# A change to a kernel

A Trainium2 kernel in raw Bass. Each change is traced through the code before it is run; then its result is given, and at the end why.

## The inputs

From the reference program:

~~~python
D_MODEL = 1024
BATCH = 1
SEQ = 256
DEPTH = 1
CHUNK = 64
D_MIX = D_MODEL
D_SSM = D_MIX // 2
D_ATT = D_MIX - D_SSM
SSM_GROUP = 16
N_SSM_GROUPS = D_SSM // SSM_GROUP
SSM_STATE = 64
HEAD_DIM = 64
N_HEADS = D_ATT // HEAD_DIM
LEFT_CHUNKS = 8
BAND = (LEFT_CHUNKS + 1) * CHUNK
MAX_REL = 128
D_FF = -(-8 * D_MODEL // (3 * 256)) * 256
D_IN = D_SSM + 3 * D_ATT
EPS = 1e-6
DT_MIN = 1e-3
DT_MAX = 1e-1
SB_HEADS = 8
DIL_GROUPS = ((128, 1), (512, 4), (2048, 16))
DIL_HEADS_PER_GROUP = 4
N_DIL_GROUPS = len(DIL_GROUPS)
DIL_HEADS = DIL_HEADS_PER_GROUP * N_DIL_GROUPS
SB_WIDTH = SB_HEADS * HEAD_DIM
DIL_WIDTH = DIL_HEADS * HEAD_DIM
DIL_OUT_WIDTH = DIL_HEADS_PER_GROUP * HEAD_DIM
IN_COLS = 3 * SB_WIDTH + 3 * DIL_WIDTH + 2 * D_MODEL
Q_BLOCK = 128
ROPE_THETA = 10000.0
PEER_HEADS = 8
PEER_NKEYS = 128
PEER_EXPERTS = PEER_NKEYS * PEER_NKEYS
PEER_QDIM = 256
PEER_HALF = PEER_QDIM // 2
PEER_TOPK = 16
PEER_TOKEN_CHUNK = 128
N_MOD = 6
_drawn_inputs = setup_inputs
def setup_inputs(seed=0):
    out = dict(first_inputs(seed))
    for name, value in second_inputs(seed + 1).items():
        if name != "x":
            out[name + "_2"] = value
    return out
def setup_inputs(seed=0):
    import zlib
    import numpy as np
    out = dict(_drawn_inputs(seed))
    spreads = {}
    factors = {'ssm_lam_re': 8.0,
     'ssm_b_glu': 8.0,
     'b_ada_2': 5.93,
     'g_mix_2': 8.0,
     'g_ffn_2': 6.362,
     'g_final_2': 2.849}
    for name, (base, spread) in spreads.items():
        noise = np.random.default_rng([zlib.crc32(name.encode()), seed]).standard_normal(out[name].shape)
        drawn = base * np.exp(spread * noise) if base else spread * noise
        out[name] = __import__('jax').numpy.asarray(drawn.astype(out[name].dtype))
    for name, factor in factors.items():
        out[name] = (out[name] * factor).astype(out[name].dtype)
    return out
~~~

## The kernel

This version passes the check below. Parts that the changes do not touch are left out, as marked.

~~~python
from contextlib import ExitStack
import concourse.bass as bass
from concourse import mybir
F32 = mybir.dt.float32
U32 = mybir.dt.uint32
I32 = mybir.dt.int32
ALU = mybir.AluOpType
ACT = mybir.ActivationFunctionType
AX = mybir.AxisListType.X
P = 128
D = 1024
SEQ = 256
NT = SEQ // P
KD = D // P
DFF = 2816
NFF = DFF // 256
GROUPS, STATE, GCH = 32, 64, 16
NST = GROUPS * STATE // P
HD = 64
HEADS = 8
DIL = 3
DIL_HEADS = 4
PEER_HEADS = 8
TOPK = 16
EPS = 1e-6
NEG = -1e30
SCALE = HD ** -0.5
RING = 6
UNIT = 2048
NU, NV = 8, 8
LAG = 8
ND = 16
U_IN, U_GLU, U_OUT, U_FF = 0, 8, 9, 13
U_IN2 = U_FF + 3 * NFF
U_GATES, U_SBO, U_DILO, U_OUT2, U_PQ = U_IN2 + 15, U_IN2 + 23, U_IN2 + 25, U_IN2 + 26, U_IN2 + 30
UNITS = U_PQ + 8
V_GMIX, V_GFFN, V_GSSM, V_GATT, V_D, V_BGLU, V_GMIX2, V_C, V_LRE, V_LIM, V_LDT = 0, 8, 16, 20, 24, 28, 32, 40, 48, 64, 80
NVEC = 96
C_ID, C_REV, C_TRI, C_ONE, C_MASK1, C_NEGM, C_BIAS, C_DM0, C_DM1, C_COS, C_SIN, C_IOTA = (
    0, 128, 256, 384, 512, 1024, 1408, 1792, 2176, 2944, 3072, 3200)
NCONST = 3216
def build(nc, x, consts, vecs, weights, sub_keys, ssm_b, ssm_c, rel_ext, g_final1, w_ada, b_ada, g_ffn2, g_final2,
          peer_u, peer_v, out, dbg=None):
    with ExitStack() as ctx:
        def sem(name):
            return ctx.enter_context(nc.semaphore(name))
        arena = ctx.enter_context(nc.sbuf_tensor("arena", [P, 53100], F32))
        psum = ctx.enter_context(nc.psum_tensor("psum", [P, 8, 512], F32))
        top = [0]
        def take(words, at=None):
            a = top[0] if at is None else at
            if at is None:
                top[0] += words
            assert a + words <= 53100, (a, words)
            return arena[:, a:a + words]
        cst = take(NCONST)
# ... lines 57 to 59 left out
        ring = take(RING * UNIT).rearrange("p (r w) -> p r w", r=RING)
# ... lines 61 to 65 left out
        ident = cst[:, C_ID:C_ID + P]
# ... lines 67 to 78 left out
        Z = take(8192, o).rearrange("p (j r t) -> p j r t", j=NST, r=2); zo = o; o += 8192
# ... lines 80 to 82 left out
        TB = hT.rearrange("p k s -> p (k s)")
        T1v = lambda c: arena[:, zo + 8192 + 256 * c:zo + 8192 + 256 * (c + 1)]
        BZ = take(1024, o).rearrange("p (c r m) -> p c r m", c=4, r=2); o += 1024
        CT = take(1024, o).rearrange("p (j r m) -> p j r m", j=NST, r=2); o += 1024
        CP = take(1024, o).rearrange("p (j r m) -> p j r m", j=NST, r=2); o += 1024
# ... lines 88 to 93 left out
        HB = take(2048, o).rearrange("p (h m) -> p h m", h=HEADS); o += 2048
# ... lines 95 to 100 left out
        E = take(8192, ada_at).rearrange("p (j r t) -> p j r t", j=NST, r=2)
# ... lines 102 to 132 left out
        xn3 = take(2048, o - 3072).rearrange("p (t d) -> p t d", t=NT)
        sba = take(768, o).rearrange("p (b n) -> p b n", b=2); o += 768
        sbl = take(768, o).rearrange("p (b n) -> p b n", b=2); o += 768
        S2 = take(1536, o).rearrange("p (b n) -> p b n", b=2); o += 1536
        PT2 = take(1536, o).rearrange("p (b n) -> p b n", b=2); o += 1536
        tmp2 = S2[:, 0, 0:512]
        rows = take(4096, ada_at).rearrange("p (v d) -> p v d", v=4)
        aa = ada_at + 4096
        osbT = take(1024, aa).rearrange("p (c s) -> p c s", c=4)
        odT = take(512, aa + 1024).rearrange("p (c s) -> p c s", c=2)
        merT = take(2048, aa + 1536).rearrange("p (c s) -> p c s", c=KD)
        gffn2r = take(1024, aa + 3584)
        gfin2r = take(1024, aa + 4608)
        o = ph
        h2 = take(2048, o).rearrange("p (t d) -> p t d", t=NT); o += 2048
        sub = take(16 * 256, o); o += 16 * 256
        qpT = take(4096, o).rearrange("p (c s) -> p c s", c=16); o += 4096
        U = [take(D, aa + D * b) for b in range(4)] + [take(D, o + D * b) for b in range(4)]; o += 4 * D
        V = [take(D, o + D * b) for b in range(6)] + [cst[:, C_MASK1 + D * b:C_MASK1 + D * (b + 1)] for b in range(2)]; o += 6 * D
        keys = cst[:, C_MASK1:C_MASK1 + UNIT].rearrange("p (c n) -> p c n", c=16)
        norm_junk = take(D, o - D)
        zeros = take(512, o); o += 512
        stg = take(512, o).rearrange("p (b n) -> p b n", b=2); o += 512
        stop = take(64, o).rearrange("p (b q k) -> p b q k", b=2, q=2); o += 64
        itop = take(64, o).bitcast(U32).rearrange("p (b q k) -> p b q k", b=2, q=2); o += 64
        itopf = take(32, o).rearrange("p (q k) -> p q k", q=2); o += 32
        cand = take(256, o); o += 256
        best = take(16, o); o += 16
        pos = take(16, o).bitcast(U32); o += 16
        ij = take(32, o).bitcast(U32).rearrange("p (q k) -> p q k", q=2); o += 32
        ijf = take(32, o).rearrange("p (q k) -> p q k", q=2); o += 32
        oh = take(512, o).rearrange("p (q k i) -> p q k i", q=2, k=TOPK); o += 512
        e12 = take(32, o).rearrange("p (q k) -> p q k", q=2); o += 32
        expert = take(32, o).bitcast(U32).rearrange("p (b k) -> p b k", b=2); o += 32
        gate = take(32, o).rearrange("p (b k) -> p b k", b=2); o += 32
        gexp = take(16, o); o += 16
        gnb, gsum, grs = take(1, o), take(1, o + 1), take(1, o + 2); o += 4
        dots = take(32, o).rearrange("p (b k) -> p b k", b=2); o += 32
        gel = take(32, o).rearrange("p (b k) -> p b k", b=2); o += 32
        diag = rows[:, 0:2, :].rearrange("p v d -> p (v d)").rearrange("p (b m) -> p b m", b=ND)
        fin = qpT[:, 0:4, :].rearrange("p c s -> p (c s)")
# ... lines 174 to 176 left out
        units_used = sem("units_used")
# ... lines 178 to 208 left out
        sub_ready, sub_out, keys_in = sem("sub_ready"), sem("sub_out"), sem("keys_in")
# ... lines 210 to 213 left out
        v_in = [sem(f"v_in{b}") for b in range(NV)]
        u_used = sem("u_used")
        v_used = sem("v_used")
        gelued, diag_ready, tile_done, acc_out = (
            sem(n) for n in ("gelued", "diag_ready", "tile_done", "acc_out"))
        zeros_ready = sem("zeros_ready")
# ... lines 220 to 222 left out
        def stepper(eng, own):
            counts = {}
            def mark(ins, s=own, loop=None):
                ins.then_inc(s, 1)
                counts[s.name] = counts.get(s.name, 0) + 1
                return counts[s.name]
            def step(ins, s=own):
                eng.wait_ge(s, mark(ins, s))
            return mark, step
        @block.sync
        def _(sp):
            sp.dma_start(xres, x.rearrange("(t p) d -> p t d", p=P)).then_inc(x_in, 16)
            sp.dma_start(vec, vecs).then_inc(vec_in, 16)
            sp.dma_start(cst[:, 0:C_MASK1], consts[:, 0:C_MASK1]).then_inc(c_in, 16)
            for s in range(RING):
                sp.dma_start(ring[:, s, :], weights[s]).then_inc(unit_in[s], 16)
                if s == 1:
                    sp.dma_start(cst[:, C_MASK1:], consts[:, C_MASK1:]).then_inc(masks_in, 16)
            rounds = (UNITS - RING) // RING
            with sp.Fori(0, rounds) as i:
                for s in range(RING):
                    sp.wait_ge(units_used, i * RING + s + 1)
                    sp.dma_start(ring[:, s, :], weights[bass.ds((i + 1) * RING + s, 1)].rearrange("a p w -> (a p) w")
                                 ).then_inc(unit_in[s], 16)
            for n in range(RING * (rounds + 1), UNITS):
                sp.wait_ge(units_used, n - RING + 1)
                sp.dma_start(ring[:, n % RING, :], weights[n]).then_inc(unit_in[n % RING], 16)
            for t in range(NT):
                sp.wait_ge(acc_out, t + 1)
                sp.dma_start(out[t * P:(t + 1) * P, :], xres[:, t, :]).then_inc(out_done, 16)
            sp.wait_ge(out_done, 16 * NT)
            if dbg is not None:
                sp.dma_start(dbg, arena[:, :]).then_inc(out_done, 16)
                sp.wait_ge(out_done, 16 * (NT + 1))
        @block.gpsimd
        def _(pool):
# ... lines 259 to 283 left out
                               ).then_inc(ada_in, 16)
            pool.wait_ge(mod_ready, 9)
            pool.wait_ge(rows_out, 8)
            pool.dma_start(gffn2r, g_ffn2.partition_broadcast(P)).then_inc(rows_in, 16)
            pool.dma_start(gfin2r, g_final2.partition_broadcast(P)).then_inc(rows_in, 16)
            pool.wait_ge(dmasked, 8)
            pool.dma_start(cst[:, C_MASK1:C_MASK1 + UNIT], sub_keys).then_inc(keys_in, 16)
            pool.wait_ge(peer_go, 1)
            def gather(table, buf, used, ahead, arrived, b, k, n, read=None):
                turn = pool.to_reg(n + ahead)
                pool.wait_ge(peer_go, 1)
                pool.wait_ge(used, turn)
                pool.indirect_dma_start(buf, None, table, bass.IndirectOffsetOnAxis(ap=expert[:, b, k:k + 1], axis=0),
                                        engine_sem=read).then_inc(arrived, 16)
            def row_u(b, k, n):
                gather(peer_u, U[k % NU], u_used, 1, u_in[k % NU], b, k, n)
            def row_v(b, k, n):
                if k == 6:
                    pool.wait_ge(sub_out, 8)
                gather(peer_v, V[k % NV], v_used, ND - NV + 1, v_in[k % NV], b, k, n, idx_read if k == TOPK - 1 else None)
            def head(b, m, last=False):
                for k in range(TOPK):
                    row_v(b, k, m * TOPK + k)
                    if k < TOPK - LAG:
                        row_u(b, k + LAG, m * TOPK + (k + LAG))
                    elif not last:
                        if k == TOPK - LAG:
                            following = pool.to_reg(m + 2)
                            pool.wait_ge(peer_go, 1)
                            pool.wait_ge(routed, following)
                        row_u(1 - b, k + LAG - TOPK, m * TOPK + (k + LAG))
            pool.wait_ge(routed, 1)
            for k in range(LAG):
                row_u(0, k, k)
            with pool.Fori(0, NT * PEER_HEADS // 2 - 1) as i:
                head(0, i * 2)
                head(1, i * 2 + 1)
# ... lines 321 to 323 left out
        def _(pe):
            mm = nc.tensor.matmul
            def unit(n, i=None, per=1):
                value = 16 * (n // RING + 1)
                pe.wait_ge(unit_in[n % RING], value if i is None else i * (16 * per) + value)
                return ring[:, n % RING, :]
            def turn(src, want, tiles=range(NT)):
                for t in tiles:
                    pe.wait_ge(xn_ready, want + t + 1)
                    for k in range(KD):
                        ins = nc.tensor.transpose(
                            psum[:, 4 + k // 2, (k % 2) * 256 + t * P:(k % 2) * 256 + (t + 1) * P],
                            src[:, t, k * P:(k + 1) * P], ident)
                        if k % 2 == 1 and t == tiles[-1]:
                            ins.then_inc(turned, 1)
            def have_hT(n):
                pe.wait_ge(hT_act, 4 * n)
                pe.wait_ge(hT_dve, 4 * n)
            def block_T(banks, lo, hi, src, lo_t=0, hi_t=SEQ):
                for c in range(4):
                    for k in range(KD):
                        w = (lo if k < 4 else hi).rearrange("p (k n) -> p k n", k=4)
                        ins = mm(psum[:, banks + c // 2, (c % 2) * 256 + lo_t:(c % 2) * 256 + hi_t],
                                 w[:, k % 4, c * P:(c + 1) * P], src[:, k, lo_t:hi_t], start=k == 0, stop=k == KD - 1)
                return ins
            def block_N(banks, lo, hi, src, tiles=range(NT)):
                for t in tiles:
                    for k in range(KD):
                        w = (lo if k < 4 else hi).rearrange("p (k n) -> p k n", k=4)
                        ins = mm(psum[:, banks + t, :], src[:, k, t * P:(t + 1) * P], w[:, k % 4, :],
                                 start=k == 0, stop=k == KD - 1)
                return ins
# ... lines 356 to 359 left out
            def bu(q):
                if q < 2:
                    pe.wait_ge(hT_act, 4); pe.wait_ge(hT_dve, 4)
                else:
                    pe.wait_ge(bu_used, q - 1)
                for j in (2 * q, 2 * q + 1):
                    r = 32 * (j % 4)
                    for ri in range(2):
                        ins = mm(psum[:, 4 + j % 4, ri * 256:ri * 256 + 256], BZ[r:r + 32, j // 4, ri, :],
                                 uT[r:r + 32, j // 4, :], start=True, stop=True)
                ins.then_inc(bu_ready, 1)
            for b in range(4):
# ... lines 372 to 374 left out
                if b == 3:
                    block_N(2, lo, hi, hT, tiles=(0,))
                    bu(2)
                    bu(3)
                    block_N(2, lo, hi, hT, tiles=(1,)).then_inc(units_used, 2)
                else:
                    block_T(2 * (b % 2), lo, hi, hT).then_inc(units_used, 2)
                if b == 0:
                    pe.wait_ge(proj_out, 2)
# ... lines 384 to 390 left out
            def scores(h):
                r, c = 64 * (h % 2), h // 2
                if h >= 2:
                    pe.wait_ge(masked, h - 1)
                bank = psum[:, h % 2, :].rearrange("p (t k) -> p t k", t=2)
                for t in range(NT):
                    mm(bank[:, t, :], qT[r:r + 64, c, t * P:(t + 1) * P], kT[r:r + 64, c, :], start=True, stop=False)
                    if t == 0:
                        mm(bank[:, 0, 0:P], rev, HB[:, h, P:2 * P], start=False, stop=True)
                    else:
                        ins = mm(bank[:, 1, :], rev, HB[:, h, :], start=False, stop=True)
                ins.then_inc(sc_ready, 1)
            def turn_probs(h):
                pe.wait_ge(probs_n, h + 1)
                if h >= 2:
                    pe.wait_ge(pT_out, h - 1)
                for n, (t, k) in enumerate(((0, 0), (1, 0), (1, 1))):
                    ins = nc.tensor.transpose(psum[:, 2 + h % 2, n * P:(n + 1) * P], S1s[h % 3][:, t, k * P:(k + 1) * P], ident)
                ins.then_inc(pT_ready, 1)
            def values(h):
                pe.wait_ge(pT_out, h + 1)
                if h % 2 == 0 and h >= 4:
                    pe.wait_ge(o_out, h // 2 - 1)
                dst = psum[64 * (h % 2):64 * (h % 2) + 64, 4 + (h // 2) % 2, :]
                mm(dst[:, 0:256], vN[:, 0, h * HD:(h + 1) * HD], PT1[:, h % 2, 0:256], start=True, stop=False)
                mm(dst[:, P:256], vN[:, 1, h * HD:(h + 1) * HD], PT1[:, h % 2, 256:384],
                   start=False, stop=True).then_inc(o_ready, 1)
            def read_states(q):
                pe.wait_ge(states_ready, q + 1)
                for j in (2 * q, 2 * q + 1):
                    c, r = j // 4, 32 * (j % 4)
                    dst = psum[r:r + 32, 6 + c // 2, (c % 2) * 256:(c % 2) * 256 + 256]
                    for ri in range(2):
                        ins = mm(dst, CP[:, j, ri, :], Z[:, j, ri, :], start=ri == 0, stop=ri == 1)
                return ins
# ... lines 426 to 436 left out
            def channel_sums(br, n):
                pe.wait_ge(sqr_ready, n)
                for k in range(4):
                    ins = mm(psum[:, 4 + n - 1, 0:256], ones, sqr[:, 4 * br + k, :], start=k == 0, stop=k == 3)
                ins.then_inc(csum_ready, 1)
# ... lines 442 to 445 left out
            for c in range(4):
                for k in range(4):
                    ins = mm(psum[:, 6 + c // 2, (c % 2) * 256:(c % 2) * 256 + 256], glu[:, k, c * P:(c + 1) * P],
                             gy[:, k, :], start=k == 0, stop=k == 3)
            ins.then_inc(units_used, 1)
            def out_half(t, b, half):
                w = unit(U_OUT + 2 * b + half).rearrange("p (k n) -> p k n", k=4)
                for k in range(4):
                    ins = mm(psum[:, 2 * t + b, :], mixT[:, 4 * half + k, t * P:(t + 1) * P], w[:, k, :],
                             start=half == 1 and k == 0, stop=half == 0 and k == 3, skip_group_check=True)
                return ins
# ... lines 457 to 465 left out
            out_half(1, 0, 0)
            out_half(1, 1, 0).then_inc(units_used, 4)
            turn(xn2, 2)
            have_hT(2)
            def gate_up(par, n, f, i=None):
                g, u = unit(n, i), unit(n + 1, i)
                if f >= 2:
                    pe.wait_ge(act_ready, f - 1 if i is None else i * 2 + (f - 1))
                for which, w in enumerate((g, u)):
                    w = w.rearrange("p (k n) -> p k n", k=KD)
                    for s in range(2):
                        for k in range(KD):
                            ins = mm(psum[:, 4 + 2 * par + which, s * 256:s * 256 + 256], w[:, k, s * P:(s + 1) * P],
                                     hT[:, k, :], start=k == 0, stop=k == KD - 1)
                ins.then_inc(units_used, 2)
            def down(par, n, f, i=None):
                w = unit(n, i).rearrange("p (s n) -> p s n", s=2)
                pe.wait_ge(act_ready, f + 1 if i is None else i * 2 + (f + 1))
                first, last = (f == 0), (i is None and f == NFF - 1)
                for s in range(2):
                    for t in range(NT):
                        for b in range(2):
                            ins = mm(psum[:, 2 * t + b, :], actT[:, par, s, t * P:(t + 1) * P], w[:, s, b * 512:(b + 1) * 512],
                                     start=first and s == 0, stop=last and s == 1, skip_group_check=True)
                ins.then_inc(units_used, 1)
            gate_up(0, U_FF, 0)
            gate_up(1, U_FF + 2, 1)
# ... lines 493 to 505 left out
            for n in range(8):
# ... lines 507 to 509 left out
                mm(psum[:, bank, :], ones, ada_acc[:, 2048 + n * 512:2048 + (n + 1) * 512],
                   start=True, stop=True).then_inc(mod_ready, 1)
            pe.wait_ge(modc_out, 1)
            pe.wait_ge(rows_out, 8)
# ... lines 514 to 516 left out
            for b in range(8):
                if b >= 2:
                    pe.wait_ge(proj_out, 8 + 2 * (b - 1))
                if b == 7:
                    w = unit(n).rearrange("p (k n) -> p k n", k=KD)
                    for t in range(NT):
                        for k in range(KD):
                            ins = mm(psum[:, 2 * (b % 2) + t, 0:256], hT[:, k, t * P:(t + 1) * P], w[:, k, :],
                                     start=k == 0, stop=k == KD - 1)
                    ins.then_inc(units_used, 1)
                    n += 1
                    continue
                lo, hi = unit(n), unit(n + 1)
                (block_T if b < 2 else block_N)(2 * (b % 2), lo, hi, hT).then_inc(units_used, 2)
                n += 2
            for c in range(12):
# ... lines 533 to 542 left out
            def gate_chunk(m):
# ... lines 544 to 557 left out
                if c == 3:
                    ins.then_inc(units_used, 2)
            pe.wait_ge(proj_out, 8 + 16)
            def logits(h, bank, stop):
                r, c = 64 * (h % 2), h // 2
                mm(psum[:, bank, 0:256], kTs[r:r + 64, c, 0:P], qTs[r:r + 64, c, :], start=True, stop=stop)
                if not stop:
                    mm(psum[:, bank, 0:256], tri, sbl[:, h % 2, 0:256], start=False, stop=False)
                    mm(psum[:, bank, P:256], ones, sbl[:, h % 2, 256:384], start=False, stop=True)
                ins = mm(psum[:, bank, 256:384], kTs[r:r + 64, c, P:256], qTs[r:r + 64, c, P:256], start=True, stop=stop)
                if not stop:
                    ins = mm(psum[:, bank, 256:384], tri, sbl[:, h % 2, 256:384], start=False, stop=True)
                return ins
            for h in range(HEADS + 2):
                if h < HEADS:
                    if h >= 2:
                        pe.wait_ge(l_ready, h - 1)
                    logits(h, h % 2, True).then_inc(z_ready, 1)
                    gate_chunk(h)
                if 1 <= h <= HEADS:
                    g = h - 1
                    pe.wait_ge(l_ready, g + 1)
                    if g >= 2:
                        pe.wait_ge(ex_ready, g - 1)
                    logits(g, 2 + g % 2, False).then_inc(cum_ready, 1)
                if h >= 2:
                    g = h - 2
# ... lines 585 to 591 left out
                    mm(dst[:, P:256], vsb[:, 1, g * HD:(g + 1) * HD], sba[:, g % 2, 256:384],
                       start=False, stop=True).then_inc(sbo_ready, 1)
            def dunit(n):
                return n % NT, n // NT
# ... lines 596 to 609 left out
            def dturn(n):
                t, i = dunit(n)
                pe.wait_ge(dprobs_n, n + 1)
                if n == 0:
                    pe.wait_ge(sbo_out, 4)
                if n >= 1:
                    pe.wait_ge(dpT_out, n)
                for m in range(DIL * (t + 1)):
                    ins = nc.tensor.transpose(psum[:, 4 + m // 4, (m % 4) * P:(m % 4 + 1) * P],
                                              S2[:, n % 2, m * P:(m + 1) * P], ident)
                ins.then_inc(dpT_ready, 1)
            def dvalues(n):
                t, i = dunit(n)
                pe.wait_ge(dpT_out, n + 1)
                if n == 0:
                    pe.wait_ge(gates_left, 4)
                dst = psum[64 * (i % 2):64 * (i % 2) + 64, 6 + (i // 2) % 2, t * P:(t + 1) * P]
                for m in range(DIL * (t + 1)):
                    g, st = m // (t + 1), m % (t + 1)
                    hd = g * DIL_HEADS + i
                    ins = mm(dst, vd[:, st, hd * HD:(hd + 1) * HD], PT2[:, n % 2, m * P:(m + 1) * P],
                             start=m == 0, stop=m == DIL * (t + 1) - 1)
                ins.then_inc(do_ready, 1)
# ... lines 633 to 643 left out
            for c in range(KD):
                if c >= 4:
                    pe.wait_ge(mer_ready, c - 3)
                ws = wsb[c // 4].rearrange("p (k n) -> p k n", k=4)
                for k in range(4):
                    ins = mm(psum[:, c % 4, 0:256], ws[:, k, (c % 4) * P:(c % 4 + 1) * P], osbT[:, k, :], start=k == 0, stop=k == 3)
                if c == 4 or c == KD - 1:
                    ins.then_inc(units_used, 1)
                for k in range(2):
                    ins = mm(psum[:, c % 4, 256:512], wdl[:, k, c * P:(c + 1) * P], odT[:, k, :], start=k == 0, stop=k == 1)
                ins.then_inc(br_ready, 1)
            pe.wait_ge(mer_ready, KD)
            for t in range(NT):
                for b in range(2):
                    ins = block_N(2 * t + b - t, unit(U_OUT2 + 2 * b), unit(U_OUT2 + 2 * b + 1), merT, tiles=(t,))
                    if t == 0:
                        ins.then_inc(*((units_used, 1) if b == 0 else (out2_ready, 1)))
                    else:
                        ins.then_inc(units_used, 2)
            def sub_scores(n, bank):
                t, g = n // 4, n % 4
                for c in range(4):
                    ins = mm(psum[:, bank, c * P:(c + 1) * P], qpT[:, 4 * g + c, t * P:(t + 1) * P],
                             keys[:, 4 * g + c, :], start=True, stop=True)
                ins.then_inc(sub_ready, 1)
            lo, hi = unit(U_PQ), unit(U_PQ + 1)
            turn(h2, 6, tiles=(0,))
            pe.wait_ge(hT_act, 12 + 4)
            block_T(0, lo, hi, hT, 0, P).then_inc(first_ready, 1)
            turn(h2, 6, tiles=(1,))
            pe.wait_ge(keys_in, 16)
            pe.wait_ge(proj_out, 24 + 2)
            sub_scores(0, 3)
            pe.wait_ge(hT_act, 12 + 8)
            block_T(0, lo, hi, hT, P, SEQ).then_inc(units_used, 2)
            for b in range(1, 4):
                if b == 1:
                    pe.wait_ge(sub_out, 1)
                else:
                    pe.wait_ge(proj_out, 24 + 2 * b)
                lo, hi = unit(U_PQ + 2 * b), unit(U_PQ + 2 * b + 1)
                block_T(2 * (b % 2), lo, hi, hT).then_inc(units_used, 2)
            pe.wait_ge(proj_out, 24 + 10)
            for n in range(1, 8):
                if n >= 5:
                    pe.wait_ge(sub_out, n - 3)
                sub_scores(n, 4 + n % 4)
            for t in range(NT):
                acc = 2 * t
                pe.wait_ge(zeros_ready, 1)
                for b in range(2):
                    mm(psum[:, acc + b, :], ident, zeros, start=True, stop=False, skip_group_check=True)
                with pe.Fori(0, PEER_HEADS // 2) as i:
                    for b in range(2):
                        for k in range(TOPK):
                            v = k % NV
                            uses = (t * PEER_HEADS + b) * (TOPK // NV) + k // NV + 1
                            pe.wait_ge(v_in[v], i * (2 * TOPK // NV * 16) + 16 * uses)
                            if k % 4 == 0:
                                pe.wait_ge(diag_ready, i * 8 + (t * PEER_HEADS + b) * 4 + k // 4 + 1)
                            for c in range(2):
                                ins = mm(psum[:, acc + c, :], diag[:, k % ND, :], V[v][:, c * 512:(c + 1) * 512],
                                         start=False, stop=False, skip_group_check=True)
                            ins.then_inc(v_used, 1)
                for c in range(2):
                    ins = mm(psum[:, acc + c, :], ident, zeros, start=False, stop=True, skip_group_check=True)
                ins.then_inc(tile_done, 1)
        @block.scalar
        def _(act):
            mark, step = stepper(act, act_step)
            A = nc.scalar.activation
            def root(n, src, dst):
                act.wait_ge(var_ready, n)
                mark(A(dst, src, ACT.Sqrt), sqrt_ready)
            def out_of_turn(n, scale, bias):
                for k in (0, 1, 4, 5):
                    act.wait_ge(turned, 4 * n + k // 2 + 1)
                    mark(A(hT[:, k, :], psum[:, 4 + k // 2, (k % 2) * 256:(k % 2) * 256 + 256], ACT.Identity, scale=scale(k), bias=bias(k)), hT_act)
            root(1, var, sq)
            act.wait_ge(vec_in, 16)
            out_of_turn(0, lambda k: vec[:, V_GMIX + k:V_GMIX + k + 1], lambda k: 0.0)
            act.wait_ge(trig_in, 1)
            mark(A(coef[3], coef[1], ACT.Sin), trig_out)
            mark(A(coef[2], coef[4], ACT.Sin), trig_out)
            def pair_out(done, banks, dst, scale=1.0, func=ACT.Copy, width=512):
                act.wait_ge(units_used, done)
                for t in range(2):
                    mark(A(dst(t), psum[:, banks + t, 0:width], func, scale=scale), proj_out)
            def cols(dst, at=0):
                return lambda t: dst[:, at + 2 * t:at + 2 * t + 2, :].rearrange("p c s -> p (c s)")
# ... lines 734 to 737 left out
            def exponentials(h):
                act.wait_ge(masked, h + 1)
                for t in range(NT):
                    n = 2 * (h % 3) + t
                    mark(A(S1s[h % 3][:, t, :], S1s[h % 3][:, t, :], ACT.Exp, bias=nmx3[:, n:n + 1],
                           accum_out=sum3[:, n:n + 1]), probs)
# ... lines 744 to 761 left out
            for c in range(4):
                act.wait_ge(yd_ready, c + 1)
                mark(A(gy[:, c, :], T1v(c), ACT.Gelu_apprx_tanh), gy_ready)
            act.wait_ge(units_used, U_GLU + 1)
            for c in range(4):
                mark(A(sg[:, c, :], psum[:, 6 + c // 2, (c % 2) * 256:(c % 2) * 256 + 256], ACT.Sigmoid,
# ... lines 768 to 775 left out
            def gate_out(par, done, f, i=None):
                act.wait_ge(units_used, done if i is None else i * 6 + done)
                if f >= 2:
                    act.wait_ge(act_ready, f - 1 if i is None else i * 2 + (f - 1))
                A(silu[:, par, :], psum[:, 4 + 2 * par, :], ACT.Silu).then_inc(silu_ready, 1)
            gate_out(0, U_FF + 2, 0)
# ... lines 782 to 799 left out
            for b in range(3):
                act.wait_ge(units_used, d + 8 + 2 * b)
                for t in range(NT):
                    src, dst = psum[:, 2 * ((3 + b) % 2) + t, :], qkd[:, t, b * 512:(b + 1) * 512]
# ... lines 804 to 810 left out
            def gates_out(p):
                if p % 2 == 0:
                    act.wait_ge(gate_ready, p // 2 + 1)
                else:
                    act.wait_ge(units_used, U_GATES + p + 1)
                mark(A(gT[:, 2 * p:2 * p + 2, :].rearrange("p c s -> p (c s)"), psum[:, 6 + p % 2 if p < 4 else 1, :], ACT.Copy), gates_left)
            for c in range(6):
# ... lines 818 to 864 left out
            def turned_tile(t):
                for b in range(4):
                    act.wait_ge(turned, 12 + 4 * t + b + 1)
                    src = psum[:, 4 + b, :].rearrange("p (c s) -> p c s", c=2)[:, :, t * P:(t + 1) * P]
                    mark(A(hT[:, 2 * b:2 * b + 2, t * P:(t + 1) * P], src, ACT.Copy), hT_act)
            def queries_out(b):
                pair_out(U_PQ + 2 * b + 2, 2 * (b % 2), cols(qpT, 4 * b))
            def scores_out(n, bank):
                act.wait_ge(sub_ready, n + 1)
                mark(A(sub[:, n * 512:(n + 1) * 512], psum[:, bank, :], ACT.Copy), sub_out)
            def stage(b, m):
                A(stg[:, b, :], sub[:, bass.ds(m * 256, 256)], ACT.Copy).then_inc(staged, 1)
            def gates(m):
                act.wait_ge(best_ready, m + 1)
                A(gexp[:, :], best[:, :], ACT.Exp, bias=gnb[:, :], accum_out=gsum[:, :]).then_inc(gexp_ready, 1)
            def gelus(b, m, quarters):
                for q in quarters:
                    act.wait_ge(u_used, m * TOPK + (4 * q + 4 + NU))
                    A(gel[:, b, 4 * q:4 * q + 4], dots[:, b, 4 * q:4 * q + 4], ACT.Gelu_apprx_tanh).then_inc(gelued, 1)
            def head(b, m, gate=True, more=True):
                gelus(b, m, (0, 1))
                if gate:
                    gates(m + 1)
                if more:
                    stage(1 - b, m + 3)
                gelus(b, m, (2, 3))
# ... lines 891 to 894 left out
            for b in range(2):
                src = psum[:, b, :].rearrange("p (c s) -> p c s", c=2)[:, :, 0:P]
                mark(A(qpT[:, 2 * b:2 * b + 2, 0:P], src, ACT.Copy), proj_out)
            scores_out(0, 3)
            act.wait_ge(sub_out, 1)
            stage(0, 0)
            turned_tile(1)
            stage(1, 1)
            act.wait_ge(units_used, U_PQ + 2)
            for b in range(2):
                src = psum[:, b, :].rearrange("p (c s) -> p c s", c=2)[:, :, P:SEQ]
                mark(A(qpT[:, 2 * b:2 * b + 2, P:SEQ], src, ACT.Copy), proj_out)
            gates(0)
            queries_out(1)
            gelus(0, 0, (0,))
            gelus(0, 0, (1,))
            queries_out(2)
            gates(1)
            queries_out(3)
            for n in range(1, 8):
                scores_out(n, 4 + n % 4)
            act.wait_ge(sub_out, 8)
            stage(0, 2)
            stage(1, 3)
            gelus(0, 0, (2, 3))
            head(1, 1)
            with act.Fori(0, 5) as i:
                head(0, i * 2 + 2)
                head(1, i * 2 + 3)
            head(0, 12)
            head(1, 13, more=False)
            head(0, 14, more=False)
            root(10, var, sq)
            head(1, 15, gate=False, more=False)
            root(11, var, sq)
        @block.vector
        def _(dve):
            mark, step = stepper(dve, dve_step)
            TT, TS = nc.vector.tensor_tensor, nc.vector.tensor_scalar
            STT = nc.vector.scalar_tensor_tensor
            roots = [0]
            def root(v, s, y, t):
                roots[0] += 1
                dve.wait_ge(sqrt_ready, roots[0])
                step(nc.vector.reciprocal(y, s))
                step(TT(t, y, y, ALU.mult))
                step(TT(t, t, v, ALU.mult))
                step(TS(t, t, -0.5, 1.5, ALU.mult, ALU.add))
                step(TT(y, y, t, ALU.mult))
            def norm(tiles=(0, 1), junk_at=None):
                lo, hi = tiles[0], tiles[-1] + 1
                for t in tiles:
                    step(nc.vector.tensor_tensor_reduce(out=junk_at, in0=xres[:, t, :], in1=xres[:, t, :], scale=1.0,
                                                        scalar=0.0, op0=ALU.mult, op1=ALU.add, accum_out=ssq[:, t:t + 1]))
                step(TS(var, ssq, 1.0 / D, EPS, ALU.mult, ALU.add), var_ready)
                root(var, sq, rstd, nt1)
            def hT_out(n, scale, bias=None):
                for k in (2, 3, 6, 7):
                    dve.wait_ge(turned, 4 * n + k // 2 + 1)
                    src = psum[:, 4 + k // 2, (k % 2) * 256:(k % 2) * 256 + 256]
                    if bias is None:
                        ins = TS(hT[:, k, :], src, scale(k), None, ALU.mult)
                    else:
                        ins = TS(hT[:, k, :], src, scale(k), bias(k), ALU.mult, ALU.add)
                    mark(ins, hT_dve)
# ... lines 960 to 967 left out
            MAGIC = 1.5 * 2.0 ** 23
            def exp_exact(dst, src):
                step(TS(n_, src, 1.4426950408889634, MAGIC, ALU.mult, ALU.add))
                step(TS(n_, n_, MAGIC, None, ALU.subtract))
                step(TS(n_, n_, -126.0, 127.0, ALU.max, ALU.min))
                step(STT(out=t_, in0=n_, scalar=-0.693359375, in1=src, op0=ALU.mult, op1=ALU.add))
                step(STT(out=t_, in0=n_, scalar=2.12194440e-4, in1=t_, op0=ALU.mult, op1=ALU.add))
                step(TS(p_, t_, 1.0 / 5040, None, ALU.mult))
                for c in (720.0, 120.0, 24.0, 6.0, 2.0, 1.0):
                    step(STT(out=p_, in0=p_, scalar=1.0 / c, in1=t_, op0=ALU.add, op1=ALU.mult))
                step(TS(t_.bitcast(I32), n_, 127.0, 2.0 ** 23, ALU.add, ALU.mult))
                step(STT(out=dst, in0=p_, scalar=1.0, in1=t_, op0=ALU.add, op1=ALU.mult))
# ... lines 980 to 1036 left out
            def e_pair(q, ri):
                return E[:, 2 * q:2 * q + 2, ri, :].unsqueeze(2).to_broadcast([P, 2, 2, SEQ])
# ... lines 1039 to 1046 left out
            def states(q):
                dve.wait_ge(turned_back, q + 1)
                for j in (2 * q, 2 * q + 1):
                    for ri in range(2):
                        ins = nc.vector.tensor_tensor_scan(Z[:, j, ri, :], r_[:, j:j + 1].to_broadcast([P, SEQ]), Z[:, j, ri, :],
                                                           0.0, ALU.mult, ALU.add)
                        (step if j % 2 and ri else mark)(ins)
                if q >= 2:
                    dve.wait_ge(states_ready, q - 1)
                z = Z[:, 2 * q:2 * q + 2, :, :]
                mark(TT(T1s[q % 2], z, e_pair(q, 0), ALU.mult))
                mark(TT(T2s[1][q % 2], z, e_pair(q, 1), ALU.mult), forward)
            def mask(h):
                b = h % 3
                dve.wait_ge(sc_ready, h + 1)
                if h == 1:
                    dve.wait_ge(turned_back, 8)
                if h >= 3:
                    dve.wait_ge(pT_ready, h - 2)
                step(TT(S1s[b], psum[:, h % 2, :].rearrange("p (t k) -> p t k", t=2), mask1, ALU.add))
                step(nc.vector.reduce_max(mx3[:, 2 * b:2 * b + 2], S1s[b], AX))
                step(TS(nmx3[:, 2 * b:2 * b + 2], mx3[:, 2 * b:2 * b + 2], -1.0, None, ALU.mult), masked)
            def normalise(h):
                b = h % 3
                dve.wait_ge(probs, 2 * h + 2)
                step(nc.vector.reciprocal(rs3[:, 2 * b:2 * b + 2], sum3[:, 2 * b:2 * b + 2]))
                mark(TS(S1s[b][:, 0, :], S1s[b][:, 0, :], rs3[:, 2 * b:2 * b + 1], None, ALU.mult))
                step(TS(S1s[b][:, 1, :], S1s[b][:, 1, :], rs3[:, 2 * b + 1:2 * b + 2], None, ALU.mult), probs_n)
# ... lines 1075 to 1083 left out
            def branch_norm(br, n):
                half = slice(256 * (n - 1), 256 * n)
                root(cv[:, half], cq[:, half], cy[:, half], ct[:, half])
                for c in range(4 * br, 4 * br + 4):
                    g = vec[:, V_GSSM + c:V_GSSM + c + 1]
                    mark(STT(out=mixT[:, c, :], in0=mixT[:, c, :], scalar=g, in1=cy[:, half], op0=ALU.mult, op1=ALU.mult), mix_ready)
            def branch_var(n):
                dve.wait_ge(csum_ready, n)
                step(TS(cv[:, 256 * (n - 1):256 * n], psum[:, 3 + n, 0:256], 1.0 / 512, EPS, ALU.mult, ALU.add), var_ready)
# ... lines 1093 to 1114 left out
            def window(w, i=None):
                at = w if i is None else i * 2 + w
                dve.wait_ge(ada_in, 16 * (w + 1) if i is None else i * 32 + 16 * (w + 1))
                dst = ada_acc[:, bass.ds(at * 512, 512)] if i is not None else ada_acc[:, w * 512:(w + 1) * 512]
                for k in range(KD):
                    ins = STT(out=dst, in0=ada_slot[:, k, :], scalar=siluc[:, k:k + 1], in1=dst, op0=ALU.mult, op1=ALU.add)
                    if k < KD - 1:
                        ins.then_inc(ada_order, 1)
                        n = w * (KD - 1) + k + 1
                        dve.wait_ge(ada_order, n if i is None else i * (2 * (KD - 1)) + n)
                    else:
                        ins.then_inc(ada_used, 1)
            def act_out(par, f, i=None):
                dve.wait_ge(silu_ready, f + 1 if i is None else i * 2 + f + 1)
                if f >= 2:
                    done = U_FF + 5 + 3 * (f - 2)
                    dve.wait_ge(units_used, done if i is None else i * 6 + done)
                TT(actT[:, par, :, :].rearrange("p f s -> p (f s)"), silu[:, par, :], psum[:, 5 + 2 * par, :],
                   ALU.mult).then_inc(act_ready, 1)
# ... lines 1134 to 1137 left out
            with dve.Fori(0, 4) as i:
# ... lines 1139 to 1141 left out
                window(5, i)
            dve.wait_ge(units_used, U_FF + 3 * NFF)
            for t in range(NT):
                for b in range(2):
# ... lines 1146 to 1206 left out
            for t in range(NT):
                for b in range(2):
                    if (t, b) == (0, 1):
                        dve.wait_ge(out2_ready, 1)
                    else:
                        dve.wait_ge(units_used, U_OUT2 + (0 if t == 0 else 2 * b + 2))
                    cs_ = slice(b * 512, (b + 1) * 512)
                    step(TT(tmp2, psum[:, 2 * t + b, :], rows[:, 0, cs_], ALU.mult))
# ... lines 1215 to 1218 left out
            LOW = -3.4e38
            def route(b, m):
                def s(ins):
                    dve.drain()
# ... lines 1223 to 1257 left out
            def dots_of(b, m, t, q):
                for k in range(4 * q, 4 * q + 4):
                    u = k % NU
                    dve.wait_ge(u_in[u], m * (TOPK // NU * 16) + 16 * (k // NU + 1))
                    nc.vector.tensor_tensor_reduce(out=U[u], in0=U[u], in1=h2[:, t, :], scale=1.0, scalar=0.0,
                                                   op0=ALU.mult, op1=ALU.add, accum_out=dots[:, b, k:k + 1]).then_inc(u_used, 1)
            def weigh(b, m, q):
                dve.wait_ge(gelued, m * 4 + q + 1)
                for k in range(4 * q, 4 * q + 4):
                    dve.wait_ge(v_used, m * TOPK + k + 1)
                    ins = TS(diag[:, k % ND, :], ident, gel[:, b, k:k + 1], gate[:, b, k:k + 1], ALU.mult, ALU.mult)
                ins.then_inc(diag_ready, 1)
            def head(b, m, t, more=True):
                dots_of(b, m, t, 0)
                dots_of(b, m, t, 1)
                weigh(b, m, 0)
                if more:
                    dve.wait_ge(idx_read, m + 1)
                    route(1 - b, m + 1)
                dots_of(b, m, t, 2)
                weigh(b, m, 1)
                dots_of(b, m, t, 3)
                weigh(b, m, 2)
                weigh(b, m, 3)
            for _ in range(NU):
                step(nc.vector.memset(junk, 0.0), u_used)
            for _ in range(ND):
                step(nc.vector.memset(junk, 0.0), v_used)
            step(nc.vector.memset(junk, 0.0), idx_read)
            step(nc.vector.memset(junk, 0.0), peer_go)
            def finish(t):
                dve.wait_ge(tile_done, t + 1)
                for c in range(2):
                    cs_ = slice(c * 512, (c + 1) * 512)
                    step(TT(fin[:, cs_], psum[:, 2 * t + c, :], rows[:, 3, cs_], ALU.mult))
                step(TT(xres[:, t, :], xres[:, t, :], fin, ALU.add))
                norm((t,), junk_at=fin)
                step(STT(out=xres[:, t, :], in0=xres[:, t, :], scalar=rstd[:, t:t + 1], in1=gfin2r, op0=ALU.mult, op1=ALU.mult), acc_out)
            route(0, 0)
            with dve.Fori(0, PEER_HEADS // 2) as i:
                head(0, i * 2, 0)
                head(1, i * 2 + 1, 0)
            with dve.Fori(0, PEER_HEADS // 2 - 1) as i:
                head(0, i * 2 + 8, 1)
                head(1, i * 2 + 9, 1)
            head(0, 14, 1)
            finish(0)
            head(1, 15, 1, more=False)
            finish(1)
def shape_constants(np):
    f = np.float32
    c = np.zeros((P, NCONST), f)
    i = np.arange(P)
# ... lines 1311 to 1317 left out
    before = (i[:, None] < i[None, :])
# ... lines 1319 to 1337 left out
    def add(w):
        assert w.shape[0] == P and w[0].size == UNIT, w.shape
        units.append(w.reshape(P, UNIT))
    def chunked(w):
        return w.reshape(w.shape[0] // P, P, w.shape[1]).transpose(1, 0, 2)
    def columns(w, lo):
        w = chunked(w)
        for k in range(0, w.shape[1], 4):
            add(w[:, k:k + 4, lo:lo + 512])
# ... lines 1347 to 1374 left out
def kernel(**inputs):
# ... lines 1376 to 1379 left out
    def cols(v):
        return v.reshape(-1, P).T
    def states(v):
        return v.reshape(NST, P).T
# ... lines 1384 to 1407 left out
    args = {k: nc.dram_tensor(f"in_{k}", v.shape, mybir.dt.from_np(v.dtype), kind="ExternalInput").ap()
            for k, v in arrays.items()}
    out = nc.dram_tensor("out_x", (SEQ, D), F32, kind="ExternalOutput").ap()
# ... lines 1411 to 1414 left out
~~~

## The check

Each version is built for the chip and then run in the instruction-level simulator with its race detector on. The run must end, and the outputs must be finite and agree with the reference within bounds. A version can fail by a data race, a semaphore race, a deadlock, NaN or inf, wrong values, a read of memory that it has not written, or a refusal by the build. The simulator fills memory that was never written with NaN and refuses most reads of bytes that still belong to an earlier tile.

## Change 1, to the kernel above

~~~diff
--- before.py
+++ after.py
@@ -660,6 +660,25 @@
                         ins.then_inc(*((units_used, 1) if b == 0 else (out2_ready, 1)))
                     else:
                         ins.then_inc(units_used, 2)
+            def open_sum(t):
+                pe.wait_ge(zeros_ready, 1)
+                for c in range(2):
+                    mm(psum[:, 4 + 2 * t + c, :], ident, zeros, start=True, stop=False, skip_group_check=True)
+            def close_sum(t):
+                for c in range(2):
+                    ins = mm(psum[:, 4 + 2 * t + c, :], ident, zeros, start=False, stop=True, skip_group_check=True)
+                ins.then_inc(tile_done, 1)
+            def products(b, m, slots=range(TOPK), i=None, last=False):
+                for k in slots:
+                    v, uses, quarters = k % NV, m * (TOPK // NV) + k // NV + 1, m * 4 + k // 4 + 1
+                    pe.wait_ge(v_in[v], 16 * uses if i is None else i * (2 * TOPK // NV * 16) + 16 * uses)
+                    if k % 4 == 0:
+                        pe.wait_ge(diag_ready, quarters if i is None else i * 8 + quarters)
+                    end = last and k == TOPK - 1
+                    for c in range(2):
+                        ins = mm(psum[:, 4 + 2 * (m // PEER_HEADS) + c, :], diag[:, k % ND, :], V[v][:, c * 512:(c + 1) * 512],
+                                 start=False, stop=end, skip_group_check=True)
+                    ins.then_inc(tile_done if end else v_used, 1)
             def sub_scores(n, bank):
                 t, g = n // 4, n % 4
                 for c in range(4):
@@ -677,6 +696,9 @@
             pe.wait_ge(hT_act, 12 + 8)
             block_T(0, lo, hi, hT, P, SEQ).then_inc(units_used, 2)
             for b in range(1, 4):
+                if b == 3:
+                    open_sum(0)
+                    products(0, 0, range(0, NV))
                 if b == 1:
                     pe.wait_ge(sub_out, 1)
                 else:
@@ -687,27 +709,19 @@
             for n in range(1, 8):
                 if n >= 5:
                     pe.wait_ge(sub_out, n - 3)
-                sub_scores(n, 4 + n % 4)
-            for t in range(NT):
-                acc = 2 * t
-                pe.wait_ge(zeros_ready, 1)
-                for b in range(2):
-                    mm(psum[:, acc + b, :], ident, zeros, start=True, stop=False, skip_group_check=True)
-                with pe.Fori(0, PEER_HEADS // 2) as i:
-                    for b in range(2):
-                        for k in range(TOPK):
-                            v = k % NV
-                            uses = (t * PEER_HEADS + b) * (TOPK // NV) + k // NV + 1
-                            pe.wait_ge(v_in[v], i * (2 * TOPK // NV * 16) + 16 * uses)
-                            if k % 4 == 0:
-                                pe.wait_ge(diag_ready, i * 8 + (t * PEER_HEADS + b) * 4 + k // 4 + 1)
-                            for c in range(2):
-                                ins = mm(psum[:, acc + c, :], diag[:, k % ND, :], V[v][:, c * 512:(c + 1) * 512],
-                                         start=False, stop=False, skip_group_check=True)
-                            ins.then_inc(v_used, 1)
-                for c in range(2):
-                    ins = mm(psum[:, acc + c, :], ident, zeros, start=False, stop=True, skip_group_check=True)
-                ins.then_inc(tile_done, 1)
+                sub_scores(n, n % 4)
+            products(0, 0, range(NV, TOPK))
+            products(1, 1)
+            with pe.Fori(0, PEER_HEADS // 2 - 1) as i:
+                products(0, 2, i=i)
+                products(1, 3, i=i)
+            close_sum(0)
+            open_sum(1)
+            with pe.Fori(0, PEER_HEADS // 2 - 1) as i:
+                products(0, 8, i=i)
+                products(1, 9, i=i)
+            products(0, 14)
+            products(1, 15, last=True)
         @block.scalar
         def _(act):
             mark, step = stepper(act, act_step)
@@ -910,13 +924,13 @@
             gelus(0, 0, (1,))
             queries_out(2)
             gates(1)
+            gelus(0, 0, (2, 3))
             queries_out(3)
             for n in range(1, 8):
-                scores_out(n, 4 + n % 4)
+                scores_out(n, n % 4)
             act.wait_ge(sub_out, 8)
             stage(0, 2)
             stage(1, 3)
-            gelus(0, 0, (2, 3))
             head(1, 1)
             with act.Fori(0, 5) as i:
                 head(0, i * 2 + 2)
@@ -1289,7 +1303,7 @@
                 dve.wait_ge(tile_done, t + 1)
                 for c in range(2):
                     cs_ = slice(c * 512, (c + 1) * 512)
-                    step(TT(fin[:, cs_], psum[:, 2 * t + c, :], rows[:, 3, cs_], ALU.mult))
+                    step(TT(fin[:, cs_], psum[:, 4 + 2 * t + c, :], rows[:, 3, cs_], ALU.mult))
                 step(TT(xres[:, t, :], xres[:, t, :], fin, ALU.add))
                 norm((t,), junk_at=fin)
                 step(STT(out=xres[:, t, :], in0=xres[:, t, :], scalar=rstd[:, t:t + 1], in1=gfin2r, op0=ALU.mult, op1=ALU.mult), acc_out)
~~~

### Trace

1. Hunks in the diff's order.
   - PE helpers: `open_sum`, `close_sum` and `products` are added. They touch banks `4 + 2 * t + c`, `diag`, `V`, `zeros_ready`, `v_in`, `diag_ready`, `v_used`, `tile_done`.
   - PE query loop: at `b == 3`, `open_sum(0)` and `products(0, 0, range(0, NV))` run before the last query block.
   - PE tail: `sub_scores` for n = 1..7 moves from banks `4 + n % 4` to `n % 4`. The two-tile loop becomes peeled calls plus two `Fori` of 3 trips. Tile 1 closes on its last product.
   - ACT: `gelus(0, 0, (2, 3))` moves from after `stage(1, 3)` to before `queries_out(3)`. `scores_out` reads bank `n % 4`.
   - DVE `finish`: reads banks `4 + 2 * t + c`.

2. Operands of the helpers. `ident` and `zeros` are SBUF F32, and the output is one bank of 512 columns, as in the removed block. `zeros_ready` is declared, and the removed block waited for it at the same value 1. The producer's line is not printed; the wait itself is kept in `open_sum`, so `zeros` is ordered for tile 0. Tile 1 repeats the same satisfied wait.

3. Are banks 4 and 5 free when `open_sum(0)` writes them? Their last earlier users are the transposes of `turn(h2, 6, tiles=(1,))`, read by ACT's `turned_tile(1)`. PE runs `pe.wait_ge(hT_act, 12 + 8)` before the second `block_T(0, ...)`. `turned_tile(0)` supplies counts 13..16 and `turned_tile(1)` 17..20, each on the reading instruction. At `b == 3` every read of banks 4..7 is therefore complete. `sub_scores(0, 3)` uses bank 3. No overlap arises here.

4. Bank clearing. The Trainium skill's PSUM page says that a `first_mm` matmul clears the written-bits of its whole bank in the quadrants it writes. Moving `sub_scores` to banks 0..3 keeps its `start=True` matmuls away from banks 4 and 5, where tile 0 is open. The last query block, b = 3, writes banks 2 and 3. The sum in banks 4 and 5 survives.

5. Reuse of banks 0..3 by `sub_scores(1..7)`. The banks are 1, 2, 3, 0, 1, 2, 3. Before them PE waits `proj_out >= 24 + 10`: two each from the two halves of block 0, then blocks 1, 2 and 3, which makes 10, so all query evacuations are finished. n = 5 reuses bank 1 after `sub_out >= 2`, which is `scores_out(1)`. n = 7 reuses bank 3 after `sub_out >= 4`, `scores_out(3)`. These close.

6. What must arrive for `products(0, 0, range(0, NV))`? With m = 0 and NV = 8, slots k = 0..7 give `uses = 0 * 2 + 0 + 1 = 1`, so PE waits `v_in[k] >= 16` for each of V[0] to V[7]. At k = 0 it waits `diag_ready >= 1`, and at k = 4 `diag_ready >= 2`.

7. Is `diag_ready` reachable? `weigh(0, 0, 0)` needs `gelued >= 1`, given by ACT's `gelus(0, 0, (0,))`, which waits `u_used >= 12`: 8 presets plus dots 0..3, from the prologue gathers `row_u(0, 0..7)`. `weigh(0, 0, 1)` needs `gelued >= 2`, u_used 16, and DVE first runs `route(1, 1)` and `dots_of(0, 0, 0, 2)`. The latter uses U gathers 8..11, which the pool issues beside `row_v` k = 0..3. The route body is partly left out; ACT's `stage(1, 1)` comes before these gelus. Nothing printed blocks the first two quarters before slot 6.

8. Who raises `v_in[6]`? Only `row_v(0, 6, 6)`, through `gather(..., v_in[k % NV], ...)`. Before it:
   `if k == 6:`
   `pool.wait_ge(sub_out, 8)`
   The diff leaves these pool lines alone. The reason is visible in the buffers: V[6] and V[7] are `cst[:, C_MASK1 + D * b:...]`, the same words as `keys`, so they may be overwritten only after all eight sub-key score blocks are done.

9. When does `sub_out` reach 8? Each `scores_out(n, bank)` adds 1 after `act.wait_ge(sub_ready, n + 1)`. `sub_ready` is raised by PE's `sub_scores(n, ...)`. `sub_scores(0, 3)` runs before the b loop, giving `sub_out = 1`. `sub_scores(1)` to `sub_scores(7)` stand after the whole `for b in range(1, 4)` loop, so behind `products(0, 0, range(0, NV))` in PE's program.

10. Following PE: slots 0..5 are multiplied once their diags arrive. At k = 6 PE waits `v_in[6] >= 16`. Pool waits `sub_out >= 8`. ACT can give no more than 1, since `sub_ready` stays at 1 until PE passes k = 6. The cycle is PE on pool, pool on ACT, ACT on PE. No timing avoids it. Is another increment of `sub_out` possible in left-out lines? The later `act.wait_ge(sub_out, 8)` follows exactly eight `scores_out` calls, and PE's `pe.wait_ge(sub_out, n - 3)` counts one per call, so the count has no other source.

11. The ACT move taken alone. `gelus(0, 0, (2, 3))` waits `u_used >= 20` for quarter 2 and `u_used >= 24` for quarter 3. The value 24 is 8 presets plus all 16 dots of head 0. Dots 14 and 15 need `row_u(0, 14)` and `row_u(0, 15)`. In pool's `head`, trip k issues `row_v(b, k, ...)` first and then `row_u(b, k + LAG, ...)`, so `row_u(0, 14)` comes after `row_v(0, 6)`, behind the same `sub_out >= 8`. The moved call stands before `queries_out(3)` and before every `scores_out(1..7)`. ACT thus blocks at `u_used >= 24` with `sub_out = 1`. In the old order these gelus came after `act.wait_ge(sub_out, 8)`, where pool was already free. This is a second cycle, pool on ACT and ACT on pool through DVE, independent of PE.

12. Remaining places. `products(0, 2, i=i)` at trip i = 0 waits `v_in >= 16 * 5` for k = 0, after heads 0 and 1 used 4 per slot; each trip adds `2 * 16 // 8 * 16 = 64`, i.e. 4 uses. At i = 2, heads 6 and 7 are reached. The second loop gives heads 8..13, then 14 and 15. For head 15, k = 15 the `tile_done` increment replaces `v_used`; DVE's last v_used wait is `15 * 16 + 15 + 1 = 256`, met by 16 presets and 240 products. `tile_done` reaches 1 from `close_sum(0)` and 2 from the last product. `finish(0)` reads banks 4 and 5 while PE fills 6 and 7. All of this is consistent but lies past the stall.

13. Weighing. Both cycles are certain on every schedule. Before them no unordered access was found among the new ones: banks 4 and 5 are guarded by `hT_act`, and V and diag reads by `v_in` and `diag_ready`. The expected first failure is a deadlock, with PE on `v_in[6]`, ACT on `u_used` (24) and pool on `sub_out >= 8`.

Verdict before the run: it deadlocks (chance of passing: 2 in 100).

### Result

The version deadlocked.

~~~text
DeadlockException: Deadlock detected!
simulate(): machine quiescent with 37 timeline(s) still parked — deadlock:
  core 0 I-134: parked on SemWait { wait: SyncWait { sync_type: semaphore, id: 220, ant_name: Some("acc_out"), wait_mode: sem_ge_imm, wait_value: Some(1), wait_reg: None }, receive_overhead_ns: 0 }
  core 0 I-2704: parked on SemWait { wait: SyncWait { sync_type: semaphore, id: 213, ant_name: Some("v_in6"), wait_mode: sem_ge_imm, wait_value: Some(16), wait_reg: None }, receive_overhead_ns: 29 }
  core 0 I-3652: parked on SemWait { wait: SyncWait { sync_type: semaphore, id: 215, ant_name: Some("u_used"), wait_mode: sem_ge_imm, wait_value: Some(24), wait_reg: None }, receive_overhead_ns: 8 }
[cut]
~~~

## Why change 1 failed

Another version passed the same check. Against the failing version:

~~~diff
--- before.py
+++ after.py
@@ -34,6 +34,7 @@
 U_IN2 = U_FF + 3 * NFF
 U_GATES, U_SBO, U_DILO, U_OUT2, U_PQ = U_IN2 + 15, U_IN2 + 23, U_IN2 + 25, U_IN2 + 26, U_IN2 + 30
 UNITS = U_PQ + 8
+assert U_PQ + 2 + RING >= UNITS
 V_GMIX, V_GFFN, V_GSSM, V_GATT, V_D, V_BGLU, V_GMIX2, V_C, V_LRE, V_LIM, V_LDT = 0, 8, 16, 20, 24, 28, 32, 40, 48, 64, 80
 NVEC = 96
 C_ID, C_REV, C_TRI, C_ONE, C_MASK1, C_NEGM, C_BIAS, C_DM0, C_DM1, C_COS, C_SIN, C_IOTA = (
@@ -148,7 +149,7 @@
         sub = take(16 * 256, o); o += 16 * 256
         qpT = take(4096, o).rearrange("p (c s) -> p c s", c=16); o += 4096
         U = [take(D, aa + D * b) for b in range(4)] + [take(D, o + D * b) for b in range(4)]; o += 4 * D
-        V = [take(D, o + D * b) for b in range(6)] + [cst[:, C_MASK1 + D * b:C_MASK1 + D * (b + 1)] for b in range(2)]; o += 6 * D
+        V = [take(D, o + D * b) for b in range(6)] + [ring[:, (U_PQ + 2) % RING, D * b:D * (b + 1)] for b in range(2)]; o += 6 * D
         keys = cst[:, C_MASK1:C_MASK1 + UNIT].rearrange("p (c n) -> p c n", c=16)
         norm_junk = take(D, o - D)
         zeros = take(512, o); o += 512
@@ -299,7 +300,7 @@
                 gather(peer_u, U[k % NU], u_used, 1, u_in[k % NU], b, k, n)
             def row_v(b, k, n):
                 if k == 6:
-                    pool.wait_ge(sub_out, 8)
+                    pool.wait_ge(units_used, U_PQ + 4)
                 gather(peer_v, V[k % NV], v_used, ND - NV + 1, v_in[k % NV], b, k, n, idx_read if k == TOPK - 1 else None)
             def head(b, m, last=False):
                 for k in range(TOPK):
~~~

Pool's `row_v` runs `if k == 6: pool.wait_ge(sub_out, 8)` because V[6] and V[7] share the `keys` words. `sub_out` stands at 1 after `scores_out(0, 3)`; the other seven increments need `sub_scores(1)` to `sub_scores(7)`. Change 1 puts `products(0, 0, range(0, NV))` before those calls. At k = 6 PE waits `v_in6 >= 16`, which Pool cannot supply.

ACT closes a second cycle. The moved `gelus(0, 0, (2, 3))` waits `u_used >= 24` = 8 presets + 16 dots, but `row_u(0, 14)` and `row_u(0, 15)` sit behind Pool's same wait. I-2704 and I-3652 show both values; I-134 on `acc_out` is downstream. Pool's own line is cut from the message, so its place is read from the code.

The passing version moves V[6] and V[7] to ring slot `(U_PQ + 2) % RING` and waits `units_used >= U_PQ + 4`, reached by query block 1, before `open_sum(0)`. The assert (U_PQ + 8 >= UNITS) shows that no later weight refills that slot. Keys are no longer overwritten, so this cures both cycles. Before the change, the products and late gelus stood after the scores.

The rule comes from the code: a semaphore wait whose increment lies behind the waiter never ends. A chip would hang too (not run).

The trace in hindsight. Steps 8 to 10 decided it, and step 11 found the second cycle; I-2704 and I-3652 confirm 16 and 24. One slip: step 8's "Only `row_v(0, 6, 6)`" is too narrow, since `row_v` at k = 14 also raises `v_in[6]`, but it comes later in Pool's order, so the cycle stands. The passing version keeps the moved gelus and products and removes both cycles through Pool's wait. That pass also supports the bank moves and counts of steps 3, 5 and 12 in the simulator. Step 7 rested partly on the left-out `route` body; PE reaching `v_in6` settles it for the first two quarters. Pool's parked line is cut.

To carry over. When consumer work is moved ahead of other work on an engine, follow each awaited semaphore back to its producer and check that producer's buffer-reuse waits, here `sub_out`, against what the mover now delays. Do the same for every engine whose calls moved.
